# A change to a kernel

A Trainium2 kernel in Tile. Each change is traced through the code before it is run; then its result is given, and at the end why.

## The inputs

From the reference program:

~~~python
D_MODEL = 2048
BATCH = 1
SEQ = 256
DEPTH = 1
HEAD_DIM = 128
N_HEADS_TOTAL = D_MODEL // HEAD_DIM
N_DIFF_HEADS = N_HEADS_TOTAL // 2
N_MOBA_HEADS = N_HEADS_TOTAL - N_DIFF_HEADS
DIFF_SUB = HEAD_DIM // 2
DIFF_W = N_DIFF_HEADS * HEAD_DIM
MOBA_W = N_MOBA_HEADS * HEAD_DIM
MIX_W = DIFF_W + MOBA_W
IN_COLS = 3 * DIFF_W + 3 * MOBA_W
ROPE_THETA = 500000.0
ROT_FRACTION = 4
MOBA_BLOCK = 256
MOBA_TOPK = 3
MOBA_Q_CHUNK = 32
DIFF_Q_CHUNK = 128
FFN_DIM = 5632
CONV_W = 3
LN_EPS = 1e-5
RMS_EPS = 1e-5
DEEPNORM_ALPHA = (2.0 * DEPTH) ** 0.25
DEEPNORM_BETA = (8.0 * DEPTH) ** -0.25
DIFF_SCALE = DIFF_SUB ** -0.5
MOBA_SCALE = HEAD_DIM ** -0.5
kernel_name = "hymba_diffattn_moba_convffn_deepnorm"
_drawn_inputs = setup_inputs
def setup_inputs(seed: int = 0) -> dict:
    key = jax.random.key(seed)
    ks = jax.random.split(key, 16)
    f32 = jnp.float32
    x = jax.random.normal(ks[0], (BATCH, SEQ, D_MODEL), f32)
    w_in = jax.random.normal(ks[1], (DEPTH, D_MODEL, IN_COLS), f32) * D_MODEL ** -0.5
    col_scale = np.ones((IN_COLS,), np.float32)
    col_scale[2 * DIFF_W:3 * DIFF_W] = DEEPNORM_BETA
    col_scale[3 * DIFF_W + 2 * MOBA_W:] = DEEPNORM_BETA
    w_in = w_in * jnp.asarray(col_scale)
    lambda_q1 = jax.random.normal(ks[2], (DEPTH, DIFF_SUB), f32) * 0.1
    lambda_k1 = jax.random.normal(ks[3], (DEPTH, DIFF_SUB), f32) * 0.1
    lambda_q2 = jax.random.normal(ks[4], (DEPTH, DIFF_SUB), f32) * 0.1
    lambda_k2 = jax.random.normal(ks[5], (DEPTH, DIFF_SUB), f32) * 0.1
    subln_g = 1.0 + 0.02 * jax.random.normal(ks[6], (DEPTH, HEAD_DIM), f32)
    w_out = jax.random.normal(ks[7], (DEPTH, MIX_W, D_MODEL), f32) * (MIX_W ** -0.5 * DEEPNORM_BETA)
    ln1_g = 1.0 + 0.02 * jax.random.normal(ks[8], (DEPTH, D_MODEL), f32)
    ln1_b = 0.02 * jax.random.normal(ks[9], (DEPTH, D_MODEL), f32)
    w_up = jax.random.normal(ks[10], (DEPTH, D_MODEL, 2 * FFN_DIM), f32) * (D_MODEL ** -0.5 * DEEPNORM_BETA)
    conv_w = jax.random.normal(ks[11], (DEPTH, CONV_W, FFN_DIM), f32) * CONV_W ** -0.5
    conv_b = 0.02 * jax.random.normal(ks[12], (DEPTH, FFN_DIM), f32)
    w_down = jax.random.normal(ks[13], (DEPTH, FFN_DIM, D_MODEL), f32) * (FFN_DIM ** -0.5 * DEEPNORM_BETA)
    ln2_g = 1.0 + 0.02 * jax.random.normal(ks[14], (DEPTH, D_MODEL), f32)
    ln2_b = 0.02 * jax.random.normal(ks[15], (DEPTH, D_MODEL), f32)
    return {"x": x, "w_in": w_in, "lambda_q1": lambda_q1, "lambda_k1": lambda_k1,
            "lambda_q2": lambda_q2, "lambda_k2": lambda_k2, "subln_g": subln_g,
            "w_out": w_out, "ln1_g": ln1_g, "ln1_b": ln1_b, "w_up": w_up,
            "conv_w": conv_w, "conv_b": conv_b, "w_down": w_down,
            "ln2_g": ln2_g, "ln2_b": ln2_b}
def setup_inputs(seed=0):
    import zlib
    import numpy as np
    out = dict(_drawn_inputs(seed))
    spreads = {}
    factors = {'lambda_k2': 6.342,
     'subln_g': 22.26,
     'ln1_g': 7.716,
     'ln1_b': 7.487,
     'conv_b': 8.0,
     'ln2_g': 7.737,
     'ln2_b': 7.666}
    for name, (base, spread) in spreads.items():
        noise = np.random.default_rng([zlib.crc32(name.encode()), seed]).standard_normal(out[name].shape)
        drawn = base * np.exp(spread * noise) if base else spread * noise
        out[name] = __import__('jax').numpy.asarray(drawn.astype(out[name].dtype))
    for name, factor in factors.items():
        out[name] = (out[name] * factor).astype(out[name].dtype)
    return out
~~~

## The kernel

This version passes the check below. Parts that the changes do not touch are left out, as marked.

~~~python
import math
from contextlib import ExitStack
import numpy as np
import concourse.bass as bass
import concourse.tile as tile
from concourse import mybir
from concourse.masks import make_identity
from concourse._compat import with_exitstack
F32 = mybir.dt.float32
F32R = mybir.dt.float32r
AF = mybir.ActivationFunctionType
ALU = mybir.AluOpType
P = 128
D = 2048
S = 256
HD = 128
NH = 16
NDIFF = 8
# ... lines 19 to 21 left out
FT = FFN // P
ROPE_THETA = 500000.0
LN_EPS = 1e-5
RMS_EPS = 1e-5
ALPHA = 2.0 ** 0.25
DIFF_SCALE = SUB ** -0.5
MOBA_SCALE = HD ** -0.5
LAM_INIT = 0.8 - 0.6 * math.exp(0.0)
MASKED = -3.0e38
C_G1, C_B1, C_W, C_CB, C_SG = 0, KT, 2 * KT, 2 * KT + 3 * FT, 2 * KT + 4 * FT
N_COLS = C_SG + 1
PAIRED = 2
WARM = 10
# ... lines 35 to 42 stand in the diff
def hymba_layer(ctx: ExitStack, tc: tile.TileContext, a: dict):
    nc = tc.nc
    PE, DVE, ACT, POOL, SP = nc.tensor, nc.vector, nc.scalar, nc.gpsimd, nc.sync
    def pool(name, bufs=1, space=None):
        kw = {} if space is None else {"space": space}
        return ctx.enter_context(tc.tile_pool(name=name, bufs=bufs, **kw))
    keep = pool("keep")
    splits = pool("splits", 6)
    work = pool("work", 2)
    psum = pool("psum", 1, bass.MemoryType.PSUM)
# ... lines 53 to 55 left out
    loaded, parts, waiting = {}, {}, {}
    stream = []
    for n in range(2):
        for p in range(VP):
            stream.append(("v", p, n, None))
    for h in range(NH):
        stream.append(("q", h, 0, a["w_qk"][h, 0]))
        stream.append(("k", h, 0, a["w_qk"][h, 1]))
    for half in range(2):
        for j in range(8):
            stream.append(("o", half, j, a["w_o"][half, j]))
    for f in range(FT):
        stream.append(("g", f, 0, a["w_u"][f, 0]))
# ... lines 69 to 75 stand in the diff
    first_o = next(i for i, s in enumerate(stream) if s[0] == "o")
    first_u = next(i for i, s in enumerate(stream) if s[0] == "g")
    first_d = next(i for i, s in enumerate(stream) if s[0] == "d")
    def pieces(i, half=None):
        cuts = [0, 2048] if half is None and stream[i][0] != "v" else [0, 1024, 2048]
        both = [(x, y) for x, y in zip(cuts, cuts[1:])]
        return [p for p in both if half is None or p[0] // 1024 == half]
    def rows_of(p, x, y):
        return 2 * p + x // 512, 2 * p + y // 512
    turn = [0, 1, 2, 3]
    def raw_tile(last=False):
        n = turn.pop(0)
        if not last:
            turn.append(n)
        return keep.tile([P, 2048], F32, name="raw", tag=f"raw{n}"), n
    def load_down(t, p, n):
        b = t.rearrange("p (b c) -> p b c", c=512)
        src = [a["w_d"][2 * p + k][:, n * 1024:(n + 1) * 1024].rearrange("p (b c) -> p b c", c=512) for k in range(2)]
        SP.dma_start(b[:, 0:4:3], src[0])
        SP.dma_start(b[:, 1:3], src[1])
    def load(i):
        if i >= NS or i in loaded or (i, 0) in parts:
# ... lines 98 to 106 left out
        if stream[i][0] == "d":
            load_down(t, *stream[i][1:3])
            return
        for x, y in pieces(i):
            if stream[i][0] == "v":
                _, p, n, _ = stream[i]
# ... lines 113 to 118 left out
    def by_dma(i, half):
        kind, h, _, _ = stream[i]
        return kind == "k" and h < NDIFF and half == 1
    def split(i, half, both=None):
# ... lines 123 to 125 left out
        if both is None:
            o = MOVE_AT if stream[i][0] in "vod" or i - first_u in (0, 1) else 0
            hi, lo = (splits.tile([P, 1088], F32R, name=n)[:, o:o + 1024] for n in ("hi", "lo"))
        else:
            hi, lo = both[:, half], both[:, 2 + half]
# ... lines 131 to 140 left out
        parts[i, half] = (hi, lo)
    def split_hi(i, half):
# ... lines 143 to 145 left out
        hi, lo = (splits.tile([P, 1088], F32R, name=n)[:, o:o + 1024] for n in ("hi", "lo"))
        t = loaded[i] if half == 0 else loaded.pop(i)
        ACT.activation(hi, t[:, half * 1024:half * 1024 + 1024], AF.Copy)
        parts[i, half] = (hi, lo)
        waiting[i, half] = t
    def split_lo(i, half):
        if (i, half) in waiting:
            hi, lo = parts[i, half]
            t = waiting.pop((i, half))
            DVE.tensor_tensor(lo, t[:, half * 1024:half * 1024 + 1024], hi.bitcast(F32), ALU.subtract)
    def split_first(i):
        t = loaded.pop(i)
        for c in range(2):
            parts[i, c] = tuple(splits.tile([P, 1088], F32R, name=n)[:, MOVE_AT:MOVE_AT + 1024] for n in ("hi", "lo"))
        for k in range(2):
            split_x(2 * i + k, 2 * i + k + 1)
            for c in range(2):
                hi, lo = (x[:, k * 512:k * 512 + 512] for x in parts[i, c])
                src = t[:, c * 1024 + k * 512:c * 1024 + k * 512 + 512]
                ACT.activation(hi, src, AF.Copy)
                DVE.tensor_tensor(lo, src, hi.bitcast(F32), ALU.subtract)
    def weights(i, x, w):
        hi, lo = parts[i, x // 1024]
# ... lines 169 to 185 left out
    def load_consts():
# ... lines 187 to 193 left out
        src = a["lams"]
# ... lines 195 to 198 left out
        half = keep.tile([P, 2], F32, name="half")
        POOL.memset(half, -0.5)
        cst["half"] = half
        cst["lam4"] = lam4
    def lambdas():
        vec, lam4 = cst["vec"], cst["lam4"]
        pr = keep.tile([P, 2, SUB], F32, name="pr", tag="sin_m")
        DVE.tensor_tensor(pr[:, 0], lam4[:, 0], lam4[:, 1], ALU.mult)
        DVE.tensor_tensor(pr[:, 1], lam4[:, 2], lam4[:, 3], ALU.mult)
        ls = keep.tile([P, 4], F32, name="ls")
        DVE.reduce_sum(ls[:, 0:2], pr, axis=mybir.AxisListType.X)
        ACT.activation(ls[:, 2:4], ls[:, 0:2], AF.Exp)
        nlam = keep.tile([P, 2], F32, name="nlam")
        DVE.tensor_tensor(nlam[:, 0:1], ls[:, 3:4], ls[:, 2:3], ALU.subtract)
        DVE.tensor_scalar(nlam[:, 1:2], nlam[:, 0:1], -LAM_INIT, None, op0=ALU.add)
        cst["nlam"] = nlam[:, 1:2]
        sg = keep.tile([P, 1], F32, name="sg")
# ... lines 216 to 219 left out
    def mm_feature(dst, i, t2):
        for k in range(KT):
            if k == KT // 2:
                middle(i)
            wh, wl = weights(i, k * P, P)
            mm(dst, wh, t2[:, k].rearrange("p j t -> p (j t)"), k == 0, False)
            mm(dst[:, 0:S], wl, t2[:, k, 0], False, k == KT - 1)
    def added(dst, src):
        ACT.activation(dst, src[:, S:2 * S], AF.Copy)
        DVE.tensor_tensor(dst, src[:, 0:S], dst, ALU.add)
    def mm_token(dst, i, x, ah, al, first, last):
        w = [weights(i, x + c * 512, 512) for c in range(len(dst))]
        for c, d in enumerate(dst):
            mm(d, ah, w[c][0], first, False)
        for c, d in enumerate(dst):
            mm(d, ah, w[c][1], False, False)
        for c, d in enumerate(dst):
            mm(d, al, w[c][0], False, last)
    heads = {}
    def head(j, h):
        if j not in heads:
            heads[j] = keep.tile([P, NH, S], F32R, name=("mh", "ml")[j], tag=("ma", "mb")[j])
        return heads[j][:, h]
    vals = keep.tile([P, 4, 2, 512], F32, name="val", tag="big")
    att = {}
    after = {}
# ... lines 246 to 251 stand in the diff
    def qk_bank(h, j):
        return bank[3 if h == j == 0 else (j + 1) % 2]
    def qk_out(h, j):
        if j == 0:
            att[h] = work.tile([P, 2, S], F32, name="m1")
        added(att[h][:, j], qk_bank(h, j))
    def rope(h):
        qk = att[h]
        if h < NDIFF:
# ... lines 261 to 266 left out
        sh = work.tile([P, 2, S], F32, name="sh", bufs=1)
        DVE.stream_shuffle(sh.rearrange("p j t -> p (j t)"), qk.rearrange("p j t -> p (j t)"), mask)
        DVE.tensor_tensor(qk, qk, c, ALU.mult)
        DVE.tensor_tensor(sh, sh, s, ALU.mult)
        DVE.tensor_tensor(qk, qk, sh, ALU.add)
    def products(h):
# ... lines 273 to 277 left out
        ks = [qk[j * r:(j + 1) * r, 1] for j in range(n)]
        for j in range(n):
            mm(SB[j][:, 0:P], qs[j][:, 0:P], ks[j][:, 0:P], True, True)
        for j in range(n):
            mm(SB[j][:, P:3 * P], qs[j][:, P:2 * P], ks[j], True, True)
    def scores(h):
        n = 2 if h < NDIFF else 1
        scale = DIFF_SCALE if h < NDIFF else MOBA_SCALE
        mx = work.tile([P, 4], F32, name="mx")
# ... lines 287 to 293 stand in the diff
                    e[:, o:o + w], sb[:, o:o + w], cst["mask"][:, 2 * P - w:], scale=1.0, scalar=MASKED,
                    op0=ALU.add, op1=ALU.max, accum_out=mx[:, 2 * j + t:2 * j + t + 1])
            es.append(e)
        DVE.tensor_scalar(nm[:, :2 * n], mx[:, :2 * n], -scale, None, op0=ALU.mult)
        att[h] = es, nm, scale
    def exps(h):
        es, nm, scale = att[h]
        n = len(es)
        sm = work.tile([P, 4], F32, name="sm")
        for j in range(n):
            for t, (o, w) in enumerate(((0, P), (P, 2 * P))):
                i = 2 * j + t
                ACT.activation(es[j][:, o:o + w], es[j][:, o:o + w], AF.Exp, bias=nm[:, i:i + 1], scale=scale,
                               accum_out=sm[:, i:i + 1])
        att[h] = es, sm
    def probs(h):
        es, sm = att[h]
        n = len(es)
        rs = work.tile([P, 4], F32, name="rs")
# ... lines 313 to 316 left out
        for t, (o, w) in enumerate(((0, P), (P, 2 * P))):
            if n == 2:
                DVE.tensor_scalar(es[1][:, o:o + w], es[1][:, o:o + w], rs[:, 2 + t:3 + t], None, op0=ALU.mult)
                DVE.scalar_tensor_tensor(p[:, o:o + w], p[:, o:o + w], rs[:, t:t + 1], es[1][:, o:o + w],
                                         op0=ALU.mult, op1=ALU.add)
# ... lines 322 to 328 left out
    def probs_out(h):
        pt = work.tile([P, 3 * P], F32, name="pt")
        ACT.activation(pt, TB[:, 0:3 * P], AF.Copy)
        att[h] = pt
    def mixed(h, scale):
        scale = cst["sg"] if scale else None
        src = OB[:, S:2 * S]
        hi, lo = head(0, h), head(1, h)
        if scale is None:
            ACT.activation(hi, src, AF.Copy)
            DVE.tensor_tensor(lo, src, hi.bitcast(F32), ALU.subtract)
# ... lines 340 to 342 left out
    def out_diff(h):
        pt, v = att[h], vals[:, h // 4]
# ... lines 345 to 348 left out
    def out_norm(h):
        on = work.tile([P, S], F32, name="on")
# ... lines 351 to 357 left out
        att[h] = on, rr
    def out_scaled(h):
        on, rr = att[h]
        for t in range(2):
            o = slice(t * P, (t + 1) * P)
            ACT.activation(on[:, o], OB[:, o], AF.Copy, scale=rr[:, t:t + 1])
        att[h] = on
    def out_diff_t(h):
        on = att.pop(h)
        for t in range(2):
            PE.transpose(OB[:, S + t * P:S + (t + 1) * P], on[:, t * P:(t + 1) * P], cst["ident"])
    def out_moba(h):
        pt, v = att.pop(h), vals[:, h // 4]
        c = slice((h % 4) * HD, (h % 4 + 1) * HD)
        mm(OB[:, S:2 * S], v[:, 0, c], pt[:, 0:S], True, False)
        mm(OB[:, S + P:2 * S], v[:, 1, c], pt[:, S:S + P], False, True)
    gb = {}
    stats = {}
    def load_gb(which, both):
        for j, n in enumerate(("g", "b")):
            t = both[:, j]
            src = a[f"ln{which}_{n}"]
            SP.dma_start(t, bass.AP(tensor=src.tensor, offset=src.offset, ap=[[0, P], [1, D]]))
            gb[n] = t
    def z_piece(t, c, src, ln, w=512, alpha=ALPHA):
        s = slice(c * w, (c + 1) * w)
        DVE.scalar_tensor_tensor(z[:, t, s], z[:, t, s], alpha, src, op0=ALU.mult, op1=ALU.add)
        if (ln, t) not in stats:
            stats[ln, t] = work.tile([P, D // w, 6], F32, name=f"st{w}")
        DVE.bn_stats(stats[ln, t][:, c], z[:, t, s])
    def ln_stats(t, ln):
        mv = work.tile([P, 2], F32, name="mv")
        ve = work.tile([P, 1], F32, name="ve")
        rstd = work.tile([P, 1], F32, name="rstd")
        DVE.bn_aggr(mv, stats[ln, t].rearrange("p c s -> p (c s)"))
        DVE.tensor_scalar(ve, mv[:, 1:2], LN_EPS, None, op0=ALU.add)
        POOL.tensor_tensor(rstd, ve, cst["half"][:, 0:1], ALU.pow)
        return mv, rstd
    kept = {}
    def act_ring():
        if "ring" not in kept:
            t = kept["ring"] = keep.tile([P, 4096], F32, name="ring", tag="mb")
            kept["raw"], kept["gb"] = t[:, 1536:3584], t[:, 3584:]
            kept["parts"], kept["sums"] = (dram.tile([PT - LATE, P, 4, S], F32R, name=n) for n in ("dparts", "dsums"))
        return kept["ring"][:, 0:1536].rearrange("p (n k t) -> p n k t", k=2, t=S)
    def act_pair(p):
# ... lines 404 to 410 stand in the diff
            return
        _, p, _, j = stream[i]
        if "back" not in kept:
            kept["back"] = keep.tile([P, 4, 4, S], F32R, name="back", tag="big")
        t = down_slot()[:, 14:].rearrange("p a (b t) -> p (a b) t", t=S) if i == NS - 1 else kept["back"][:, j % 4]
        POOL.dma_start(t, kept["parts"][p])
        for h in range(2):
            aparts[i, h] = t[:, 2 * h], t[:, 2 * h + 1]
        if seven(i):
            if "sback" not in kept:
                kept["sback"] = keep.tile([P, 2, 4, S], F32R, name="sback", tag="mb")
            t = kept["sback"][:, j % 2]
            POOL.dma_start(t, kept["sums"][p])
            sums[i] = [(t[:, 2 * h, k * P:(k + 1) * P], t[:, 2 * h + 1, k * P:(k + 1) * P]) for h in range(2)
                       for k in range(2)]
    def down_slot():
        if "slot" not in kept:
            kept["slot"] = keep.tile([P, 16, 512], F32R, name="slot", tag="t2")
        return kept["slot"]
    gates = {}
    def gate_in(f, g):
        vec = cst["vec"]
        gates[f] = work.tile([P, S], F32, name="gc", tag="on")
        ACT.activation(gates[f], g, AF.Identity, bias=vec[:, C_CB + f:C_CB + f + 1],
                       scale=vec[:, C_W + 2 * FT + f:C_W + 2 * FT + f + 1])
    def gate_taps(f, g):
        gc = gates[f]
        w = [cst["vec"][:, C_W + j * FT + f:C_W + j * FT + f + 1] for j in range(2)]
        DVE.scalar_tensor_tensor(gc[:, 1:], g[:, 0:S - 1], w[1], gc[:, 1:], op0=ALU.mult, op1=ALU.add)
        DVE.scalar_tensor_tensor(gc[:, 2:], g[:, 0:S - 2], w[0], gc[:, 2:], op0=ALU.mult, op1=ALU.add)
    def gate_out(f):
        ACT.activation(gates[f], gates[f], AF.Silu)
    def act_out(f, u):
        DVE.tensor_tensor(act_pair(f // 2)[:, f % 2], u, gates.pop(f), ALU.mult)
    aparts, sums = {}, {}
    sevens = [p for kind, p, n, j in stream if (kind, n) == ("d", 1) and j in SEVEN["d"][1]]
    def seven(i):
        kind, p, n, j = stream[i]
# ... lines 449 to 457 stand in the diff
        for j, (kind, q, _, _) in enumerate(stream):
            if kind == "d" and q == p:
                aparts[j, k] = (hi, lo)
    gap = []
    def act_sums(i):
        kind, p, _, _ = stream[i]
        if kind == "d":
            return
        x = [xraw[:, k * S:(k + 1) * S] for k in (2 * p + 1, 2 * p)]
        f = work.tile([P, 2, 2, P], F32, name="vf", tag="sh", bufs=1)
        f = [f[:, 0], f[:, 1]]
        a11, a21, a12, a22 = (x[k][:, t * P:(t + 1) * P] for k in range(2) for t in range(2))
        DVE.tensor_tensor(f[0][:, 0], a21, a11, ALU.subtract)
        DVE.tensor_tensor(f[0][:, 1], a22, a21, ALU.subtract)
        DVE.tensor_tensor(f[1][:, 0], f[0][:, 1], a11, ALU.add)
        DVE.tensor_tensor(f[1][:, 1], a12, f[1][:, 0], ALU.subtract)
        sums[i] = f
    def act_sums_split(i):
        if stream[i][0] == "d":
            return
        f = sums[i]
        out = []
        for j in range(2):
# ... lines 481 to 488 stand in the diff
        sums[i] = out
    blocks = {}
    def blocks_raw(i):
        kind, p, n, _ = stream[i]
        t = loaded[i].rearrange("p (b c) -> p b c", c=512)
        if kind == "d":
            slot = down_slot()
            hi, lo = slot[:, 0:7], slot[:, 7:14]
        else:
            lo = keep.tile([P, 7, 512], F32R, name="vlo", tag="ma")
            hi = keep.tile([P, 7, 512], F32R, name="vhi", tag="mb")
        b11, _, b22, b12 = ORDER[kind]
        f = [work.tile([P, 512], F32, name="tf", tag="m1") for _ in range(2)]
        blocks[i] = (hi, lo, f)
        if kind == "v":
            ACT.activation(lo[:, 0:3], t[:, 0:3], AF.Copy, scale=-1.0)
            POOL.dma_start(lo[:, 0:3], t[:, 0:3], accum_op=ALU.add)
        DVE.tensor_tensor(f[0], t[:, b11], t[:, b12], ALU.subtract)
        DVE.tensor_tensor(f[1], t[:, b12], t[:, b22], ALU.add)
        for j in range(2):
            ACT.activation(hi[:, 3 + j], f[j], AF.Copy)
        if kind == "v":
            ACT.activation(hi[:, 0:3], t[:, 0:3], AF.Copy)
    def blocks_lo(i, *js):
        hi, lo, f = blocks[i]
        for j in js:
            DVE.tensor_tensor(lo[:, 3 + j], f[j % 2 if j < 2 else 0], hi[:, 3 + j].bitcast(F32), ALU.subtract)
    def blocks_whole(i):
        if stream[i][0] == "d":
            hi, lo, _ = blocks[i]
            t = raws_of.pop(i).rearrange("p (b c) -> p b c", c=512)
            ACT.activation(hi[:, 0:3], t[:, 0:3], AF.Copy)
            DVE.tensor_tensor(lo[:, 0:3], t[:, 0:3], hi[:, 0:3].bitcast(F32), ALU.subtract)
    raws_of = {}
    def blocks_sum(i, j):
        t = loaded[i].rearrange("p (b c) -> p b c", c=512)
        f = blocks[i][2]
        _, b21, b22, _ = ORDER[stream[i][0]]
        DVE.tensor_tensor(f[0], t[:, b21 if j else b22], f[0], ALU.subtract)
        if j == 1:
            raws_of[i] = loaded.pop(i)
    def blocks_hi(i, j):
        hi, _, f = blocks[i]
        ACT.activation(hi[:, 5 + j], f[0], AF.Copy)
    CB = ((bank[0], bank[1]), (bank[2], bank[3]))
    MB = {1: bank[4], 5: bank[5], 6: bank[6], 7: bank[7]}
    counts, total = {}, {}
    def mm_count(key, dst, lhs, rhs):
        n = counts[key] = counts.get(key, 0) + 1
        if key in total:
            mm(dst, lhs, rhs, n == 1, n == total[key])
    def mm_three(key, dst, lhs, rhs):
        for x, y in ((0, 0), (0, 1), (1, 0)):
            mm_count(key, dst, lhs[x], rhs[y])
    def mm_d(i, t, cs, k):
        kind, _, n, _ = stream[i]
        ts = slice(t * P, (t + 1) * P)
        ah, al = (x[:, ts] for x in aparts[i, k])
        w = [weights(i, 1024 * c + 512 * k if kind == "v" else (1536 * c if k == 0 else 512 + 512 * c), 512) for c in cs]
        for lhs, j in ((ah, 0), (ah, 1), (al, 0)):
            for c, wc in zip(cs, w):
                mm_count((kind, n, t, c), CB[t][c], lhs, wc[j])
    def mm_pair(i, c, k):
        kind, _, n, _ = stream[i]
        ah, al = aparts[i, k]
        w = weights(i, 1024 * c + 512 * k, 512)
        for lhs, j in ((ah, 0), (al, 0), (ah, 1)):
            for t in range(2):
                mm_count((kind, n, t, c), CB[t][c], lhs[:, t * P:(t + 1) * P], w[j])
    def mm_seven(i, then={}):
        kind, _, n, _ = stream[i]
        hi, lo, _ = blocks.pop(i)
        s3, s1, s2, s4 = sums.pop(i)
        (h0, l0), (h1, l1) = (aparts[i, k] for k in ((0, 1) if kind == "d" else (1, 0)))
        a11, a12, a22 = (h0[:, 0:P], l0[:, 0:P]), (h1[:, 0:P], l1[:, 0:P]), (h1[:, P:], l1[:, P:])
        b11, b21, b22, _ = ORDER[kind]
        for m, lhs, b in ((5, s1, 3), (7, s3, 4), (6, s2, 5), (4, a22, 6), (1, a11, b11), (2, a12, b21), (3, s4, b22)):
            t, c = {2: (0, 0), 3: (0, 1), 4: (1, 0)}.get(m, (None, None))
            key, dst = ((kind, n, m), MB[m]) if t is None else ((kind, n, t, c), CB[t][c])
            if m == 4:
                middle(i)
            mm_three(key, dst, lhs, (hi[:, b], lo[:, b]))
# ... lines 571 to 597 stand in the diff
        DVE.tensor_tensor(side["t"][:, 1, j], f, side["t"][:, 0, j].bitcast(F32), ALU.subtract)
    def s_hi(j):
        ACT.activation(side["sh"][j], side["s"][j], AF.Copy)
    def s_lo(j):
        DVE.tensor_tensor(side["sl"][j], side["s"][j], side["sh"][j].bitcast(F32), ALU.subtract)
    def down_act_sums(p):
        x, f = act_pair(p), side["s"]
# ... lines 605 to 625 stand in the diff
            for t in range(2):
                for c in range(2):
# ... lines 628 to 633 stand in the diff
        load(i)
    for i in range(WARM):
        mm(bank[7], idle[:, 0:P], idle, True, True)
    for i in range(2):
        split_first(i)
        load(4 + i)
    split(2, 0)
    def begin(i):
        urgent(i)
        j = i + 2
# ... lines 644 to 646 left out
        elif j - 1 < NS and seven(j - 1):
# ... lines 648 to 659 left out
    def middle(i):
# ... lines 661 to 669 left out
        elif i + 3 < NS and not seven(i + 3):
            split(i + 3, 0)
        pending(i + 0.5)
    def urgent(i):
        for _, _, fn, args in sorted((x for x in after.get(i, ()) if x[0] < LATER), key=lambda x: x[:2]):
# ... lines 675 to 684 left out
    def v_shared(n):
# ... lines 686 to 688 left out
        for t, c, m in ((0, 1, 5), (1, 1, 5), (0, 0, 0), (None, None, 6), (0, 1, 0), (None, None, 7), (1, 0, 0), (1, 1, 0)):
            dst = u if t is None else v[t, c]
# ... lines 691 to 693 left out
    def run_v(i):
        _, p, n, _ = stream[i]
# ... lines 696 to 725 left out
    def run_a(i):
        kind, h, _, _ = stream[i]
# ... lines 728 to 767 left out
    def mm_o(i, kk, t):
        _, half, j, _ = stream[i]
# ... lines 770 to 773 left out
    def mm_o_columns(i, t, c):
        _, half, j, _ = stream[i]
# ... lines 776 to 820 left out
        hi = hh[:, 4 * c:4 * c + 4, ts]
# ... lines 822 to 824 left out
    def mm_first(t, c):
        ts = slice(t * P, (t + 1) * P)
        for kk in range(4):
            k = 4 * c + kk
            wh, wl = weights(first_u + k // 8, k % 8 * S, S)
            dst = bank[4 + t][:, 0:S]
# ... lines 831 to 891 left out
    split(first_u + 2, 0)
    split(first_u + 2, 1)
    load(first_u + 6)
# ... lines 895 to 897 left out
    for j in range(2):
        split(first_u + 3, j)
        done(first_u + j)
    load(first_u + 7)
    split(first_u + 4, 0)
    def load_piece(r):
        c, j = divmod(r, 2)
        src = a["ln1_g" if j == 0 else "ln1_b"]
        SP.dma_start(kept["gb"], bass.AP(tensor=src.tensor, offset=src.offset + c * 512, ap=[[0, P], [1, 512]]))
    def h_piece(r, t):
        c, j = divmod(r, 2)
        y = z[:, t, c * 512:(c + 1) * 512]
        if j == 0:
            DVE.scalar_tensor_tensor(y, y, ALPHA, kept["gb"], op0=ALU.mult, op1=ALU.mult)
        else:
            DVE.scalar_tensor_tensor(y, kept["gb"], ALPHA, y, op0=ALU.mult, op1=ALU.add)
    halves = {}
    def up_copy(i):
        t = work.tile([P, 2, S], F32, name="ub", tag="sh", bufs=1)
        ACT.activation(t.rearrange("p j t -> p (j t)"), up_bank(i), AF.Copy)
        halves[i] = t
    def up_bank(i):
        j = i - first_u
        return bank[j if j < 8 else 3]
    def up_sum(i):
        u = halves[i]
        DVE.tensor_tensor(u[:, 0], u[:, 0], u[:, 1], ALU.add)
        return u[:, 0]
    def up_products(i):
        dst = up_bank(i)
        for k in range(KT):
            if i == first_u + 2 and k == KT // 2:
                for t in range(2):
                    first_t(t)
# ... lines 932 to 941 stand in the diff
        if i == first_u + 3:
            gate_in(0, bank[0][:, 0:S])
            gate_taps(0, bank[0][:, 0:S])
        if i > first_u + 2:
# ... lines 946 to 963 stand in the diff
            gate_taps(f, u)
# ... lines 965 to 1012 stand in the diff
        if i == first_d - 1:
            split_act(first_d, 1)
            split_act(first_d + 1, 0)
        if i == first_u + 2:
            act_ring()
# ... lines 1018 to 1064 stand in the diff
        for j in range(512 // w):
            DVE.bn_stats(stats[2, t][:, c * 512 // w + j], z[:, t, c * 512 + j * w:c * 512 + (j + 1) * w])
    last = range(NS - PAIRED_END, NS)
    eps = work.tile([P, 1], F32, name="eps", tag="ss")
    root = work.tile([P, 1], F32, name="root", tag="ss")
    DVE.memset(eps, LN_EPS)
    ACT.activation(root, eps, AF.Sqrt)
    def mm_d_end(j):
        for i in last:
            for k in range(2):
                wh, wl = weights(i, 1536 - 512 * k + j * 256, 256)
                ah, al = (x[:, P:2 * P] for x in aparts[i, k])
                dst = MB[5 + j][:, 0:256]
                mm(dst, ah, wh, i == last[0] and k == 0, False)
                mm(dst, ah, wl, False, False)
                mm(dst, al, wh, False, i == last[-1] and k == 1)
    for part in range(2):
        at(first_d + LATE + part, shared_out, 0, part)
    for i in range(first_d, NS - PAIRED_END):
        begin(i)
        _, p, n, j = stream[i]
        if i == last[0] - 1:
            act_back(last[3])
            ends = (down_slot()[:, 0:8].rearrange("p (a b) c -> p a (b c)", b=2),
                    keep.tile([P, 4, 1024], F32R, name="end", tag="mb"))
            for j, end in zip(last[2:], ends):
                for k in range(2):
                    split(j, k, end)
            for part in range(2):
                shared_out(1, part)
        if seven(i):
            mm_seven(i)
        else:
            for k in range(2):
                mm_d(i, 0, [0, 1], k)
            if n == 0 and p == PT - 1:
                for c in range(2):
                    z_add(0, 0, c, CB[0][c])
            elif i < last[0] - 1:
                middle(i)
            for k in range(2):
                mm_d(i, 1, [0, 1], k)
            done(i)
            if n == 0 and p == PT - 1:
                for c in range(2):
                    z_add(0, 1, c, CB[1][c])
# ... lines 1111 to 1117 stand in the diff
    def centre(mv, rstd):
        nm = work.tile([P, 1], F32, name="nm2")
        DVE.scalar_tensor_tensor(nm, mv[:, 0:1], -1.0, rstd, op0=ALU.mult, op1=ALU.mult)
        return nm
    def finish_pool(t, nm, rstd, c):
        s = slice(c * 512, (c + 1) * 512)
        ACT.activation(z[:, t, s], z[:, t, s], AF.Identity, scale=rstd, bias=nm)
        POOL.tensor_tensor(z[:, t, s], z[:, t, s], gb["g"][:, s], ALU.mult)
        POOL.tensor_tensor(z[:, t, s], z[:, t, s], gb["b"][:, s], ALU.add)
    def centred(t, mv, c):
        s = slice(c * 512, (c + 1) * 512)
        DVE.scalar_tensor_tensor(z[:, t, s], z[:, t, s], mv[:, 0:1], gb["g"][:, s], op0=ALU.subtract, op1=ALU.mult)
    def scaled(t, rstd, o, w):
        s = slice(o, o + w)
        DVE.scalar_tensor_tensor(z[:, t, s], z[:, t, s], rstd, gb["b"][:, s], op0=ALU.mult, op1=ALU.add)
    def store(t, c0, c1):
        SP.dma_start(out[t][:, c0:c1], z[:, t, c0:c1])
    gv = work.tile([P, P], F32, name="gv", tag="on")[0:32]
    vhl = work.tile([P, 2, P], F32R, name="vhl", tag="pt")
    vh, vl = vhl[0:32, 0], vhl[0:32, 1]
    side = work.tile([P, P], F32R, name="side", tag="m1")[0:6]
    raw_rows = keep.tile([P, D // 2], F32, name="rr", tag="raw0")
    rows = keep.tile([P, D // 2], F32R, name="rows", tag="raw1")
    for j, n in enumerate(("g", "b")):
        SP.dma_start(gv[16 * j:16 * j + 16], a[f"ln2_{n}"].rearrange("(k c) -> k c", c=P))
    for c in range(2):
# ... lines 1144 to 1146 left out
        z_piece(0, 2 + c, CB[0][c], 2, alpha=1.0)
        if c == 0:
            ACT.activation(vh, gv, AF.Copy)
            DVE.tensor_tensor(vl, gv, vh.bitcast(F32), ALU.subtract)
            for j, part in enumerate((vh, vh, vl)):
                for r in range(2):
                    SP.dma_start(raw_rows[2 * j + r:2 * j + r + 1].rearrange("o (k c) -> o k c", c=P),
                                 part[16 * r:16 * r + 8].bitcast(F32))
    z_add(1, 1, 1, CB[1][1])
    g_at = (bank[3], bank[7])
    for c in range(2):
        ACT.activation(g_at[c], gb["g"][:, c * 512:(c + 1) * 512], AF.Copy)
# ... lines 1159 to 1181 left out
    ends = (bank[0], bank[1])
# ... lines 1183 to 1267 left out
~~~

## The check

Each version is built for the chip and then run in the instruction-level simulator with its race detector on. The run must end, and the outputs must be finite and agree with the reference within bounds. A version can fail by a data race, a semaphore race, a deadlock, NaN or inf, wrong values, a read of memory that it has not written, or a refusal by the build. The simulator fills memory that was never written with NaN and refuses most reads of bytes that still belong to an earlier tile. Tile gives a tile its slot at its first write; tiles of one tag take their slots in the order in which the code first writes them, while other ready work may be reordered; a deadlock over slots is found when the kernel is built.

## Change 1, to the kernel above

~~~diff
--- before.py
+++ after.py
@@ -35,8 +35,9 @@
 PAIRED_END = 4
 PT = FT // 2
 VP = KT // 2
-SEVEN = {"v": ((), range(1, 8, 3)), "d": (range(PT - 2), range(3, 16, 3))}
 LATE = 2
+EARLY = 10
+SEVEN = {"v": ((), range(1, 8, 3)), "d": (range(PT - LATE), (3, 6))}
 ORDER = {"v": (1, 0, 2, 3), "d": (0, 1, 2, 3)}
 MOVE_AT, STAND_AT = 8, 8
 @with_exitstack
@@ -69,7 +70,7 @@
         stream.append(("u", f, 0, a["w_u"][f, 1]))
     for p in range(PT - 2, PT):
         stream.append(("d", p, 0, p))
-    for j, p in enumerate((*range(PT - LATE, PT), PT - LATE - 1, *range(PT - LATE - 1))):
+    for j, p in enumerate((*range(PT - LATE, PT), PT - LATE - 1, *range(EARLY, PT - LATE - 1))):
         stream.append(("d", p, 1, j))
     NS = len(stream)
     first_q = 2 * VP
@@ -246,6 +247,13 @@
     LATER = 9
     def at(step, fn, *args, rank=LATER):
         after.setdefault(step, []).append((rank, len(after.get(step, ())), fn, args))
+    e_tile, e_count = {}, [0, 0]
+    def e_place(j, dtype=F32):
+        if dtype not in e_tile:
+            e_tile[dtype] = keep.tile([P, 6, 3 * P], dtype, name="e", tag="e")
+        n = e_count[j] % 3
+        e_count[j] += 1
+        return e_tile[dtype][:, 3 * j + n]
     def score_banks(h):
         return (bank[2], bank[3]) if h < NDIFF and h % 2 else (bank[4], bank[5])
     TB, OB = bank[6], bank[7]
@@ -287,7 +295,7 @@
         nm = work.tile([P, 4], F32, name="nm")
         es = []
         for j in range(n):
-            e = work.tile([P, 3 * P], F32, name=f"e{j}", bufs=3)
+            e = e_place(j)
             sb = score_banks(h)[j]
             for t, (o, w) in enumerate(((0, P), (P, 2 * P))):
                 DVE.tensor_tensor_reduce(
@@ -404,7 +412,7 @@
         return act_ring()[:, p % 3]
     def act_spill(p):
         SP.dma_start(kept["parts"][p].bitcast(F32), side["x"].bitcast(F32))
-        if p in sevens:
+        if p < EARLY or p in sevens:
             SP.dma_start(kept["sums"][p].bitcast(F32), side["sp"].bitcast(F32))
     def act_back(i):
         if i >= NS or stream[i][2] == 0 or stream[i][1] >= PT - LATE:
@@ -449,9 +457,11 @@
         return kind in SEVEN and (j if kind == "d" else p) in SEVEN[kind][n] and (kind, n) != ("d", 0)
     def split_act(i, k):
         _, p, n, _ = stream[i]
-        hi, lo = (work.tile([P, S], F32R, name=n, tag="pt") if (p, k) == (PT - 1, 1) else
-                  work.tile([P, STAND_AT + S], F32R, name=n, tag=g, bufs=3)[:, STAND_AT:]
-                  for n, g in (("ah", "e0"), ("al", "e1")))
+        if "ends" not in kept:
+            kept["ends"] = keep.tile([P, 6, 3 * P], F32R, name="ends", tag="e")
+        n = 2 * (p - PT + LATE) + k
+        hi, lo = (work.tile([P, S], F32R, name=g, tag="pt") if (p, k) == (PT - 1, 1) else
+                  kept["ends"][:, 3 * j + n, STAND_AT:STAND_AT + S] for j, g in enumerate(("ah", "al")))
         src = act_pair(p)[:, k]
         ACT.activation(hi, src, AF.Copy)
         DVE.tensor_tensor(lo, src, hi.bitcast(F32), ALU.subtract)
@@ -481,8 +491,11 @@
             o = (STAND_AT, 0)[j]
             if j == 1 and not gap:
                 gap.append(work.tile([P, 8], F32, name="gap", bufs=1))
-            hi, lo = (work.tile([P, o + S], F32R, name=n, tag=g, bufs=b)[:, o:].rearrange("p (k t) -> p k t", t=P)
-                      for n, g, b in ((("vh", "e0", 3), ("vl", "e1", 3)), (("wh", "pt", 2), ("wl", "on", 2)))[j])
+            if j == 0:
+                hi, lo = (e_place(k, F32R)[:, o:o + S] for k in range(2))
+            else:
+                hi, lo = (work.tile([P, S], F32R, name=n, tag=g) for n, g in (("wh", "pt"), ("wl", "on")))
+            hi, lo = (x.rearrange("p (k t) -> p k t", t=P) for x in (hi, lo))
             ACT.activation(hi, f[j], AF.Copy)
             DVE.tensor_tensor(lo, f[j], hi.bitcast(F32), ALU.subtract)
             out += [(hi[:, k], lo[:, k]) for k in range(2)]
@@ -571,27 +584,58 @@
             if m in then:
                 then[m]()
     side, raw0 = {}, {}
-    def down_raw(p):
-        if p >= PT - 2:
+    jobs = []
+    for p in range(EARLY):
+        jobs.append((1, p, 4 * p + 8, 2 if p == EARLY - 1 else 4))
+    jobs.append((0, 0, 4 * EARLY + 6, 4))
+    for p in range(EARLY, PT - LATE):
+        jobs.append((0, p, 4 * p + 10, 2))
+        if p - EARLY + 1 < EARLY:
+            jobs.append((0, p - EARLY + 1, 4 * p + 12, 2))
+    FLUSH = EARLY
+    def fresh(j):
+        return jobs[j][1] >= EARLY or jobs[j][0] == 1
+    def steps(u):
+        for j, (_, _, first, length) in enumerate(jobs):
+            if first <= u < first + length:
+                k = 4 // length
+                return j, range((u - first) * k, (u - first + 1) * k)
+        return -1, range(u - 4, u - 3) if 4 <= u < 8 else range(0)
+    def down_raw(j):
+        if j >= len(jobs):
             return
-        if p % 2 == 0:
-            if p == 0:
+        n, p, _, _ = jobs[j]
+        if j % 2 == 0:
+            if j == 0:
                 side["raw"] = raw_tile(True)
             else:
                 side["raw"] = keep.tile([P, 2048], F32, name="raw", tag=f"raw{side['raw'][1]}"), side["raw"][1]
-            raw0[p] = side["raw"][0]
-        else:
-            raw0[p] = kept["raw"]
-        load_down(raw0[p], p, 0)
-    def raw_of(p):
-        return raw0[p].rearrange("p (b c) -> p b c", c=512)
+            raw0[j] = side["raw"][0]
+        else:
+            raw0[j] = kept["raw"]
+        load_down(raw0[j], p, n)
+    def raw_of(j):
+        return raw0[j].rearrange("p (b c) -> p b c", c=512)
+    def operands(j):
+        if fresh(j):
+            return side["x"], side["sp"]
+        if "more" not in side:
+            t = keep.tile([P, 2304], F32R, name="more", tag="e")
+            side["more"] = [t[:, o:o + 1024].rearrange("p (a t) -> p a t", t=S) for o in (0, 1024)]
+        return side["more"]
+    def act_reload(j):
+        if j >= len(jobs) or fresh(j):
+            return
+        for t, src in zip(operands(j), (kept["parts"], kept["sums"])):
+            POOL.dma_start(t, src[jobs[j][1]])
     def down_tiles():
         side["t"] = keep.tile([P, 2, 4, 512], F32R, name="tslot", tag="ma")
         side["f"] = [work.tile([P, 512], F32, name="tf", tag="m1") for _ in range(2)]
         side["s"] = [keep.tile([P, 2, P], F32, name="sf", tag=g) for g in ("cos_m", "sin_m")]
         side["sp"] = keep.tile([P, 4, S], F32R, name="sp", tag="four")
-        side["sh"], side["sl"] = ([side["sp"][:, 2 * j + i].rearrange("p (k t) -> p k t", t=P) for j in range(2)]
-                                  for i in range(2))
+        side["sh"], side["sl"] = shares(side["sp"])
+    def shares(sp):
+        return ([sp[:, 2 * j + i].rearrange("p (k t) -> p k t", t=P) for j in range(2)] for i in range(2))
     def t_hi(j, f):
         ACT.activation(side["t"][:, 0, j], f, AF.Copy)
     def t_lo(j, f):
@@ -605,21 +649,23 @@
         DVE.tensor_tensor(f[0], x[:, :, P:2 * P], x[:, 0].rearrange("p (t c) -> p t c", c=P), ALU.subtract)
         DVE.tensor_tensor(f[1][:, 0], f[0][:, 1], x[:, 0, 0:P], ALU.add)
         DVE.tensor_tensor(f[1][:, 1], x[:, 1, 0:P], f[1][:, 0], ALU.subtract)
-    def down_products(p):
-        t, r, x = side["t"], side["r"], side["x"]
-        sh, sl = side["sh"], side["sl"]
+    def down_products(j):
+        t, r = side["t"], side["r"]
+        x, sp = operands(j)
+        sh, sl = shares(sp)
+        n = "early" if jobs[j][0] else 0
         (s3, s1), (s2, s4) = ([(sh[j][:, k], sl[j][:, k]) for k in range(2)] for j in range(2))
         a11, a12, a22 = ((x[:, k], x[:, k + 1]) for k in (0, 2, 2))
         a11, a12, a22 = ([y[:, c:c + P] for y in b] for b, c in ((a11, 0), (a12, 0), (a22, P)))
         for m, lhs, w, b in ((5, s1, t, 0), (7, s3, t, 1), (6, s2, t, 2), (4, a22, t, 3), (1, a11, r, 0), (2, a12, r, 1),
                              (3, s4, r, 2)):
             at_ = {2: (0, 0), 3: (0, 1), 4: (1, 0)}.get(m)
-            key, dst = (("d", 0, m), MB[m]) if at_ is None else (("d", 0, *at_), CB[at_[0]][at_[1]])
-            for x, y in ((0, 0), (0, 1), (1, 0)):
-                yield key, dst, lhs[x], w[:, y, b]
+            key, dst = (("d", n, m), MB[m]) if at_ is None else (("d", n, *at_), CB[at_[0]][at_[1]])
+            for y, z_ in ((0, 0), (0, 1), (1, 0)):
+                yield key, dst, lhs[y], w[:, z_, b]
     for kind, pairs in (("v", VP), ("d", PT)):
         for n in range(2):
-            np_ = pairs - (PAIRED_END if kind == "d" and n == 1 else 0)
+            np_ = pairs - (PAIRED_END + EARLY if kind == "d" and n == 1 else 0)
             n7 = len(SEVEN[kind][n])
             for m in MB:
                 total[kind, n, m] = 3 * n7
@@ -628,6 +674,8 @@
                     total[kind, n, t, c] = 6 * (np_ - n7) + (3 * n7 if (t, c) != (1, 1) else 0)
                     if kind == "d" and n == 1 and (t, c) != (1, 1):
                         total[kind, n, t, c] += 6 * PAIRED_END
+    for m in (*MB, (0, 0), (0, 1), (1, 0)):
+        total[("d", "early", m) if m in MB else ("d", "early", *m)] = 3 * EARLY
     idle = keep.tile([P, 512], mybir.dt.bfloat16, name="idle", tag="cos_m")
     DVE.memset(idle, 0.0)
     for i in range(4):
@@ -932,10 +980,40 @@
             wh, wl = weights(i, k * P, P)
             mm(dst, wh, h2[:, k].rearrange("p j t -> p (j t)"), k == 0, False)
             mm(dst[:, 0:S], wl, h2[:, k, 0], False, k == KT - 1)
-    CUTS = (0, 5, 10, 15, 21)
+    def cuts(j, u):
+        _, _, first, length = jobs[j]
+        if length == 2:
+            c = (0, 9, 21)
+        elif j == FLUSH:
+            c = (0, 0, 7, 14, 21)
+        else:
+            c = (0, 5, 10, 15, 21)
+        return c[u - first], c[u - first + 1]
+    def z_add(n, t, c, src):
+        s = slice((2 * n + c) * 512, (2 * n + c + 1) * 512)
+        DVE.tensor_tensor(z[:, t, s], z[:, t, s], src, ALU.add)
+    def shared_out(n, part, early=False):
+        if part == 0:
+            kept["u"] = kept["gb"] if early else work.tile([P, 512], F32, name="u", tag="sh", bufs=1)
+        u = kept["u"]
+        if part == 0:
+            ACT.activation(u, MB[1], AF.Copy)
+            z_add(n, 0, 1, MB[5])
+            z_add(n, 1, 1, MB[5])
+            z_add(n, 0, 0, u)
+            DVE.tensor_tensor(u, MB[6], u, ALU.add)
+        else:
+            z_add(n, 0, 1, u)
+            DVE.tensor_tensor(u, MB[7], u, ALU.add)
+            z_add(n, 1, 0, u)
+            z_add(n, 1, 1, u)
     def up_step(i):
         q, s = divmod(i - first_u, 4)
-        p, now, nxt = q - 2, 2 <= q, 1 <= q < PT - 1
+        j, now = steps(i - first_u)
+        nxt = now if j + 1 < len(jobs) else ()
+        new = now if j >= 0 and fresh(j) else ()
+        if j < 0:
+            now = new = ()
         f = (i - 1 - first_u) // 2
         up_products(i)
         u = None
@@ -946,18 +1024,27 @@
             u = up_sum(i - 1)
             if s % 2 == 0:
                 act_out(f, u)
+        if j == FLUSH and 0 in now:
+            shared_out(1, 0, True)
+        if j == FLUSH and 1 in now:
+            shared_out(1, 1, True)
+        if j == FLUSH and 2 in now:
+            for t, c in ((1, 0), (0, 0), (0, 1)):
+                z_add(1, t, c, CB[t][c])
         split_hi(i + 2, 0)
         if s % 2 == 1 and u is not None:
             gate_in(f, u)
-        if s == 0 and now:
+        if 0 in now:
             if "r" not in side:
                 t = keep.tile([P, 4096], F32R, name="rslot", tag="big")
                 side["r"] = t[:, 0:3072].rearrange("p (a b c) -> p a b c", b=3, c=512)
                 side["x"] = t[:, 3072:].rearrange("p (a t) -> p a t", t=S)
-            w = raw_of(p)
-            ACT.activation(side["r"][:, 1], w[:, 0:3], AF.Copy, scale=-1.0)
-            POOL.dma_start(side["r"][:, 1], w[:, 0:3], accum_op=ALU.add)
+            w = raw_of(j)
+            if fresh(j):
+                ACT.activation(side["r"][:, 1], w[:, 0:3], AF.Copy, scale=-1.0)
+                POOL.dma_start(side["r"][:, 1], w[:, 0:3], accum_op=ALU.add)
             DVE.tensor_tensor(side["f"][0], w[:, 1], side["f"][0], ALU.subtract)
+        if 0 in new:
             s_hi(1)
         split_lo(i + 2, 0)
         if s % 2 == 1 and u is not None:
@@ -965,48 +1052,51 @@
         if i == first_u + 3:
             gate_out(0)
             act_out(0, bank[0][:, S:2 * S])
-        if s == 0 and now:
+        if 0 in now:
             t_hi(3, side["f"][0])
+        if 0 in new:
             s_lo(1)
         split_hi(i + 2, 1)
         if s % 2 == 1 and u is not None:
             gate_out(f)
-        if s == 0 and now:
+        if 0 in now:
             t_lo(3, side["f"][0])
-            r = q - 2
-            if r < 8:
-                h_piece(r, 0)
-        if s == 1 and now:
-            x, y = act_pair(p), side["x"]
+        if s == 0 and 2 <= q < 10:
+            h_piece(q - 2, 0)
+        if 1 in new:
+            x, y = act_pair(jobs[j][1]), side["x"]
             for h in (1, 0):
                 ACT.activation(y[:, 2 * h], x[:, h], AF.Copy)
                 DVE.tensor_tensor(y[:, 2 * h + 1], x[:, h], y[:, 2 * h].bitcast(F32), ALU.subtract)
-            ACT.activation(side["r"][:, 0, 0], raw_of(p)[:, 0], AF.Copy)
+        if 1 in now:
+            r_hi(j, 0, 1)
         split_lo(i + 2, 1)
-        if s == 1 and nxt:
-            if q == 1:
+        if 1 in nxt:
+            if j < 0:
                 down_tiles()
-            w = raw_of(p + 1)
+            w = raw_of(j + 1)
             DVE.tensor_tensor(side["f"][0], w[:, 0], w[:, 3], ALU.subtract)
-            down_act_sums(p + 1)
-        if s == 2:
-            if now:
-                ACT.activation(side["r"][:, 0, 1:3], raw_of(p)[:, 1:3], AF.Copy)
-            if nxt:
-                w = raw_of(p + 1)
-                t_hi(0, side["f"][0])
-                DVE.tensor_tensor(side["f"][1], w[:, 3], w[:, 2], ALU.add)
-                t_lo(0, side["f"][0])
-                t_hi(1, side["f"][1])
-                t_lo(1, side["f"][1])
-            if now and q - 2 < 8:
-                h_piece(q - 2, 1)
-        if s == 3 and nxt:
-            w = raw_of(p + 1)
+            if fresh(j + 1):
+                down_act_sums(jobs[j + 1][1])
+        if 2 in now:
+            r_hi(j, 1, 3)
+        if 2 in nxt:
+            w = raw_of(j + 1)
+            t_hi(0, side["f"][0])
+            DVE.tensor_tensor(side["f"][1], w[:, 3], w[:, 2], ALU.add)
+            t_lo(0, side["f"][0])
+            t_hi(1, side["f"][1])
+            t_lo(1, side["f"][1])
+        if s == 2 and 2 <= q < 10:
+            h_piece(q - 2, 1)
+        if 3 in nxt:
+            w = raw_of(j + 1)
             DVE.tensor_tensor(side["f"][0], w[:, 2], side["f"][0], ALU.subtract)
-            s_hi(0)
+            if fresh(j + 1):
+                s_hi(0)
             t_hi(2, side["f"][0])
-            s_lo(0)
+            if fresh(j + 1):
+                s_lo(0)
             t_lo(2, side["f"][0])
         if i == first_d - 2:
             split_act(first_d, 0)
@@ -1018,47 +1108,37 @@
             down_raw(0)
         if q == 1 and s == 0:
             down_raw(1)
-        if s == 3 and q >= 2:
-            down_raw(q)
-        if s == 1 and now:
-            act_spill(p)
+        if 3 in now:
+            down_raw(j + 2)
+        if 1 in new:
+            act_spill(jobs[j][1])
+        if 0 in now:
+            act_reload(j + 1)
         if s == 2 and 1 <= q < 9:
             load_piece(q - 1)
-        if s == 2 and p == (PT - 3) // 2 * 2:
+        if 2 in now and j == (len(jobs) - 1) // 2 * 2:
             turn.insert(0, side["raw"][1])
             load(i + 5)
         load(i + (5 if len(turn) == 3 else 6))
         if i == first_d - 1:
             load_gb(2, keep.tile([P, 2, D], F32, name="gb2", tag="ma"))
         if now:
-            if s == 0:
-                side["products"] = list(down_products(p))
-            for key, dst, lhs, rhs in side["products"][CUTS[s]:CUTS[s + 1]]:
+            if 0 in now:
+                side["products"] = list(down_products(j))
+            x, y = cuts(j, i - first_u)
+            for key, dst, lhs, rhs in side["products"][x:y]:
                 mm_count(key, dst, lhs, rhs)
         up_copy(i)
         done(i)
+    def r_hi(j, x, y):
+        w, r = raw_of(j)[:, x:y], side["r"]
+        ACT.activation(r[:, 0, x:y], w, AF.Copy)
+        if not fresh(j):
+            DVE.tensor_tensor(r[:, 1, x:y], w, r[:, 0, x:y].bitcast(F32), ALU.subtract)
     for i in range(first_u + 2, first_d):
         up_step(i)
     act_out(FT - 1, up_sum(first_d - 1))
     split_act(first_d + 1, 1)
-    def z_add(n, t, c, src):
-        s = slice((2 * n + c) * 512, (2 * n + c + 1) * 512)
-        DVE.tensor_tensor(z[:, t, s], z[:, t, s], src, ALU.add)
-    def shared_out(n, part):
-        if part == 0:
-            kept["u"] = work.tile([P, 512], F32, name="u", tag="sh", bufs=1)
-        u = kept["u"]
-        if part == 0:
-            ACT.activation(u, MB[1], AF.Copy)
-            z_add(n, 0, 1, MB[5])
-            z_add(n, 1, 1, MB[5])
-            z_add(n, 0, 0, u)
-            DVE.tensor_tensor(u, MB[6], u, ALU.add)
-        else:
-            z_add(n, 0, 1, u)
-            DVE.tensor_tensor(u, MB[7], u, ALU.add)
-            z_add(n, 1, 0, u)
-            z_add(n, 1, 1, u)
     def z_stats(t, c, w):
         if (2, t) not in stats:
             stats[2, t] = work.tile([P, D // w, 6], F32, name=f"st{w}")
@@ -1111,7 +1191,7 @@
                 middle(i)
                 for t in range(2):
                     for c in range(2):
-                        at(i + 6 + 3 * t, z_stats, t, c, (512, 256)[t])
+                        at(i + 4 + 3 * t, z_stats, t, c, (512, 256)[t])
         for k in range(2):
             aparts.pop((i, k))
     out = a["out"].rearrange("(t p) d -> t p d", p=P)
~~~

### Trace

1. Hunks in order.
 - Constants: `EARLY = 10`, `SEVEN["d"] = (range(20), (3, 6))`.
 - Stream: n=1 keeps p = 20, 21, 19, 10..18.
 - `e_place`: one `keep` tile per dtype, tag `e`, replaces work tags `e0`/`e1` in `scores`, `split_act` and `act_sums_split`.
 - `act_spill` also spills sums for p < 10.
 - `jobs`, `steps`, `operands`, `act_reload`, `shares`: a schedule of 30 jobs, and tile `more` (tag `e`).
 - `down_products` and `total`: new "early" keys on the same MB and CB banks.
 - `cuts`, `shared_out(early)`, `z_add`: moved up, plus a flush into z.
 - `up_step`: conditions become `k in now/new/nxt`. `r_hi` is new.
 - `z_stats` is registered two steps earlier.

2. Job table. FT=44, PT=22. Early jobs 0..8 start at u=8,12,...,40 with length 4. Job 9 covers 44-45 and job 10 = (0,0) covers 46-49. Job 11 = (0,10) covers 50-51, job 12 = (0,1) 52-53, and so on to job 28 = (0,9) at 84-85 and job 29 = (0,19) at 86-87. The up loop runs u=2..87, so there is neither gap nor overlap. u=4..7 give j=-1 with `nxt` steps 0..3, so `down_tiles` runs at u=5 as before.

3. Are activations ready? `act_out` for f=2p+1 comes at u=4p+4. `down_act_sums` for p=9 runs at u=41 (ready at 40), p=10 at 47 (ready 44), p=11 at 52 (ready 48), p=19 at 84 (ready 80). The ring has three slots: pair 12 overwrites pair 9 from u=50, and 9 was last read at 44. Pair 13 overwrites pair 10 from u=54, and 10 was last read at 50. This closes.

4. Matmul counts. "early": ten jobs with three products per m, and `total` is `3 * EARLY` = 30 for 5, 6, 7, 1 and the three CB keys. n=0: twenty jobs give 60 per MB key, and p=20, 21 add 12 to each CB key, 72 in all (12 for (1,1)). n=1: `np_` = 22-14 = 8, n7 = 2, so (1,1) gets 36 = six plain pairs times 6, and the others 36+6+24. j=3 and j=6 are p=10 and 13, at first_d+5 and first_d+8, both before the last four. All agree.

5. Flush: could job 10 overwrite a bank before it is read? At u=46 `shared_out(1, 0, True)` reads MB[1], MB[5], MB[6], and `cuts` gives (0,0), no product. At u=47 part 1 reads MB[7], then products 0..6 write MB[5], MB[7], MB[6]. At u=48 the three CB banks are added to z, then products 7..13 write MB[6], bank 2, MB[1]. Products for banks 0 and 1 come at 49. Every read stands before its overwrite, and Tile orders same-bank accesses. The up projection uses bank 3 from u=10 on, a bank no early key touches; u=8 and u=9 also take `bank[3]`.

6. Is the sum right? (0,1) gets M5 + (M1+M6) + CB01, and (1,0) gets M1+M6+M7 + CB10. This is the formula of `shared_out(0, ...)`, at columns 1024 and up. z has been scaled by `h_piece`, last at u=38, so the addition at 46 is not scaled again; the tail uses `alpha=1.0`. The scratch `kept["gb"]` was last read by `h_piece` at 38, and no `load_piece` follows q=8. Width 512 F32 fits.

7. Do two-step jobs overwrite operands too soon? `cuts` is (0, 9, 21): the first step issues m=5, 7, 6, which read t0, t1, t2 and s1, s3, s2. The second step then rewrites t0..t2 and `sh[0]`. t3 is rewritten in step 0 of the next job, after m=4. `s_hi(1)` writes sp[2] in the next job's step 0, after s4 was issued. `f[0]` goes raw difference, t2 value, t3 value in the same order, and `t_lo(3)` precedes the next overwrite. For length 4, t0 and t1 are rewritten at step 2 after ten products. The flush job has issued seven by then, and m=7 ends at product 5. This closes.

8. `r`: a reloaded job writes r hi and lo through `r_hi` at steps 1 and 2. For length 2, block 0 is written in the first step, blocks 1 and 2 in the second, and products 12 and up are issued later in the second. For the flush job, products 12, 13 need block 0, written at 47. The lo formula w - hi is what the fresh path builds by negate and accumulate. The operands are all SBUF at partition 0, so the Trainium skill's rule on two inputs in different quadrants is met.

9. Reloads. Who writes `parts[0]` and `sums[0]`? Job 0's `act_spill`, at u=9, for all p < 10 because of the new test. `act_reload(10)` runs at u=44, `act_reload(12)` at u=50, after job 10's products at 49. The layouts agree: x is hi0, lo0, hi1, lo1, and `shares` indexes sp alike. For p=9 the spill is at 44 and the reload at u=82. The DMA goes from GpSimd, float32r to float32r, the engine the Trainium skill's DMA page requires if that counts as a cast. DRAM tiles carry dependencies. Each reload writes 1024+1024 of 2304 elements, all that is read.

10. Tag `e`, one slot. First writes: F32R (v sevens), F32 (scores), `more` (u=44), `ends` (u=86). v steps end before head 0 is scored, heads end long before u=44, and `more` is last read by job 28 at u=85. Size 6*384*4 = 9216 bytes, equal to the two former tags of 3*1536 bytes. `split_act` uses n=0,1,2 for three pairs and `pt` for (21,1). Rotation: v sevens use n=0,1,2 once each. Scores rotate by three, as the three buffers did, now as overwrites in code order. A fault needs `scores(h+3)` coded before `probs(h)` or its transposes. The calls in `run_a` are left out, but `att[h]` chains one head through its stages, and nothing printed shows such depth.

11. Raw slots. Even jobs use a raw tag, odd jobs `kept["raw"]`. `down_raw(j + 2)` stands after `r_hi(j, 1, 3)`. The slot returns to `turn` when j = 29//2*2 = 28, at u=85, after that job's last raw read. `load(90)` and `load(91)` then make four outstanding raws (88..91), against four slots. This closes.

12. Tag `ma`: at u=87 `load_gb(2, ...)` writes gb2, but job 29's products 9..11 read `side["t"][..., 3]` later in that same step. Formerly t was last read at u=86. Does this deadlock or corrupt? The slot comes at the first write, and the release of `tslot` depends on all its accessors, including those products. They need t3 and x, both made by instructions coded earlier, none from gb2. The gb2 DMA waits on PE, and PE waits on nothing behind it on SP. It is a delay, not a cycle.

13. Tail. `z_stats` now lands on first_d+5 and first_d+8, which are the two seven steps; the loop ends at first_d+9. `begin` and `middle` run in seven steps too. The body of `pending` is left out. The sums those statistics need end with `shared_out(0, 1)` at first_d+3. `ends` takes slot blocks 0:8 and tag `mb` at first_d+9, after `mm_seven(first_d+8)` used the blocks and `sback`.

14. Weighing. No printed line gives a failure. The riskiest new access is gb2's write ahead of the last t reads, closed by `tslot`'s release depending on those products. The residue is the unseen `pending` and head order. Forecast: the version passes.

Verdict before the run: it passes the check (chance of passing: 80 in 100).

### Result

The version passed the check.

## Why change 1 passed

A near version read memory that it had not written, or went out of bounds:

~~~text
RuntimeError: Attempt to read data for sbuf tensor st256_9856 (id: 1180) accessed memory that's partially uninitialized
~~~

From that version to this one:

~~~diff
--- before.py
+++ after.py
@@ -1192,5 +1192,5 @@
                 for t in range(2):
                     for c in range(2):
-                        at(i + 6 + 3 * t, z_stats, t, c, (512, 256)[t])
+                        at(i + 4 + 3 * t, z_stats, t, c, (512, 256)[t])
         for k in range(2):
             aparts.pop((i, k))
~~~

The place most easily broken is the deferred call in the last hunk. `EARLY = 10` cuts the n=1 "d" entries from 22 to 12 (p = 20, 21, 19, 10..18). With the two n=0 entries NS is first_d+14, and `range(first_d, NS - PAIRED_END)` ends at first_d+9, where it used to end at first_d+19.

The calls are registered at i = first_d+1. With `at(i + 4 + 3 * t, z_stats, ...)` they fall at first_d+5 for t=0 and first_d+8 for t=1, both inside the loop and after `shared_out(0, 1)` at first_d+3.

The near version's `i + 6 + 3 * t` gives first_d+7 and first_d+10. No loop step begins at first_d+10, so the t=1 calls never run. Among these deferred calls width 256 belongs to t=1 alone, which fits the tensor `st256_9856` in the message. That tile has 8 groups; the lost calls would write the four for columns 0 to 1023. "partially uninitialized" agrees with the tail filling the others, and the refused read is likely `bn_aggr` in `ln_stats`; the message does not name the instruction.

In the kernel before the change the same offset was safe because first_d+10 lay within the longer loop. The deciding rule is that a deferred call runs only if its step is visited. `urgent` shows it with `after.get(i, ())`; the `z_stats` calls have rank `LATER`, which `urgent` skips, so they rest on `pending`, whose body is left out. The message bears the rule out.

On a chip. No chip run of this version is shown, and a pass in the simulator leaves that open.

The trace in hindsight. One detail of step 1 is false: `split_act` does not use `e_place` but a tile of its own, `ends`, on the same tag, as step 10 has it. Step 13 decided it: it placed `z_stats` on first_d+5 and first_d+8 and the loop's end on first_d+9, and all three recount. It did not say that the old offset would have fallen at first_d+10, and step 14 ranked the gb2 write as the riskiest access instead.

The pass settles for the simulator the two doubts left open: the deferred calls do run in the seven steps, though the body of `pending` is left out, and the single tag `e` tile holds across heads, though step 10 rested on the left-out `run_a`. It also settles that step 12's wait on `tslot` makes no cycle.

To carry over. When a change shortens a loop that serves calls deferred by a step offset, recompute each registered step against the new last step; a call whose step is never visited does not run, and what it alone should write in its buffer stays unwritten.
